# A change to a kernel

A Trainium2 kernel in raw Bass. Each change is traced through the code before it is run; then its result is given, and at the end why.

## The inputs

From the reference program:

~~~python
D_MODEL = 1024
BATCH = 1
SEQ = 256
DEPTH = 1
DEC_BATCH = 8
DEC_SEQ = 8
PAST_LEN = 2048
PAGE_SIZE = 128
CHUNK = 128
A_GROUPS = 8
A_GROUP_DIM = D_MODEL // 8
A_WIDTH = A_GROUPS * A_GROUP_DIM
POOL_WINDOWS = (2, 4, 8, 16)
POOL_GROUPS = len(POOL_WINDOWS)
POOL_GROUP_DIM = D_MODEL // 8
POOL_WIDTH = POOL_GROUPS * POOL_GROUP_DIM
POOL_HIST = max(POOL_WINDOWS) - 1
MEM_LEN = 256
MEM_HEADS = 4
MEM_HEAD_DIM = D_MODEL // 8
MEM_WIDTH = MEM_HEADS * MEM_HEAD_DIM
N_BRANCHES = 3
OFF_P = 2 * A_WIDTH
OFF_Q = OFF_P + POOL_WIDTH
OFF_G = OFF_Q + MEM_WIDTH
C_IN = OFF_G + N_BRANCHES * D_MODEL
N_EXPERTS = 32
TOP_K = 4
D_FF = D_MODEL
SWIGLU_LIMIT = 7.0
SWIGLU_ALPHA = 1.702
EXPERT_BLOCK = 128
LN_EPS = 1e-5
DN_ALPHA = (2 * DEPTH) ** 0.25
DN_BETA = (8 * DEPTH) ** -0.25
kernel_name = 'gated_hybrid_chunkmlp_pool_memattn_moe'
~~~

The reference program's inputs, by name, type and shape:

~~~text
x_prompt: float32 [1, 256, 1024]
x_sample: float32 [8, 8, 1024]
state_pool: float32 [1, 8, 15, 512]
cache_mem_k: float32 [1, 8, 256, 4, 128]
cache_mem_v: float32 [1, 8, 256, 4, 128]
mem_prompt: float32 [1, 256, 1024]
w_in: float32 [1, 1024, 6144]
b_in: float32 [1, 6144]
ln_v_g: float32 [1, 1024]
ln_v_b: float32 [1, 1024]
w_s: float32 [1, 8, 128, 128]
b_s: float32 [1, 8, 128]
w_a_out: float32 [1, 1024, 1024]
w_pool: float32 [1, 4, 128, 128]
ls_pool: float32 [1, 512]
w_b_out: float32 [1, 512, 1024]
w_mk: float32 [1, 1024, 512]
w_mv: float32 [1, 1024, 512]
w_m_out: float32 [1, 512, 1024]
w_o: float32 [1, 1024, 1024]
ln1_g: float32 [1, 1024]
ln1_b: float32 [1, 1024]
w_r: float32 [1, 1024, 32]
b_r: float32 [1, 32]
w1: float32 [1, 32, 1024, 2048]
b1: float32 [1, 32, 2048]
w2: float32 [1, 32, 1024, 1024]
b2: float32 [1, 32, 1024]
ln2_g: float32 [1, 1024]
ln2_b: float32 [1, 1024]
~~~

## The kernel

This version passes the check below. Parts that the changes do not touch are left out, as marked.

~~~python
from contextlib import ExitStack
import concourse.bass as bass
from concourse import mybir
F32 = mybir.dt.float32
F32R = mybir.dt.float32r
BF16 = mybir.dt.bfloat16
I32 = mybir.dt.int32
ALU = mybir.AluOpType
ACT = mybir.ActivationFunctionType
AX = mybir.AxisListType
# ... lines 11 to 16 stand in the diff
GA = 8
HEADS, MEM = 4, 256
PG, HIST = 4, 15
WINDOWS = [2, 4, 8, 16]
NE, TOPK = 32, 4
CAP = 64
PASSES = T // CAP
SCALE = float(P) ** -0.5
# ... lines 25 to 33 left out
TILE_ORDER = (2, 0, 1)
# ... lines 35 to 76 left out
def build(nc, a, o):
    ctx = ExitStack()
    with ctx:
        def sem(name):
            return ctx.enter_context(nc.semaphore(name))
# ... lines 82 to 87 left out
        def at(name, shape, off, dt=F32):
            return nc.alloc_sbuf_tensor_at(name, shape, dt, offset=off)
# ... lines 90 to 108 left out
        yacc = at("yacc", [P, 3, D], rX)
# ... lines 110 to 121 left out
        rD = region(10240)
# ... lines 123 to 128 left out
        bvb = at("bvb", [P, 2, D], rE)
# ... lines 130 to 136 left out
        b2x = at("b2x", [3 * NE, D], rE + 8192)
        x_hi = at("x_hi", [P, 3, D], rE, F32R)
        ln2 = at("ln2", [P, 2, D], rE + 12288)
        b2s = at("b2s", [3 * NE, D], rE + 20480, BF16)
        rF = region(10240)
        qT = at("qT", [P, HEADS, T], rF)
# ... lines 143 to 148 stand in the diff
        Pp = at("Pp", [P, HEADS, 2, MEM], rG)
        pout = at("pout", [P, PG * P], rG)
        ln1 = at("ln1", [P, 2, D], rG)
        gm, sg, lin = (at(n, [P, 512], rG + 2048 * i) for i, n in enumerate(("gm", "sg", "lin")))
# ... lines 153 to 161 left out
        act_s = at("act_s", [P, 512], rJ + 4096)
        actT = at("actT", [P, 4, 2, CAP], rJ + 6144)
        pickT = at("pickT", [P, T], rJ + 8192)
# ... lines 165 to 173 left out
        ident = small("ident", [P, P])
# ... lines 175 to 194 left out
        wr = small("wr", [P, KD, NE])
        brb = small("brb", [P, NE])
        mx = small("mx", [P, 10])
        nmx = small("nmx", [P, 10])
# ... lines 199 to 204 stand in the diff
        lg = small("lg", [P, 3, NE])
        top8 = small("top8", [P, 3, 8])
        gt = at("gt", [P, 3, NE], rH)
        eq = at("eq", [P, 3, NE], rH + 384)
# ... lines 209 to 218 left out
        ps = ctx.enter_context(nc.psum_tensor("ps", [P, 8, 512], F32))
        slot_full = [sem(f"slot_full{i}") for i in range(HR)]
        big_full = [sem(f"big_full{i}") for i in range(BIGS)]
        spare_full = sem("spare_full")
        slot_free = sem("slot_free")
        bank_full = [sem(f"bank_full{i}") for i in range(8)]
        bank_free = [sem(f"bank_free{i}") for i in range(8)]
        x_in = [sem(f"x_in{tt}") for tt in range(3)]
        bias_in, vparam_in, const_in, ws_in, hist_in, ln_in, b1_in, b2_in = (sem(n) for n in (
            "bias_in", "vparam_in", "const_in", "ws_in", "hist_in", "ln_in", "b1_in", "b2_in"))
        cv_out, mkv_out, pout_out, hist_out, y_out = (sem(n) for n in (
            "cv_out", "mkv_out", "pout_out", "hist_out", "y_out"))
        consts, ops_pool, ops_dve = sem("consts"), sem("ops_pool"), sem("ops_dve")
        first_low = sem("first_low")
        w_high, w_low, x_high, mem_high, a_high, a_low, o_high, yb_high, h_high, h_low = (sem(n) for n in (
            "w_high", "w_low", "x_high", "mem_high", "a_high", "a_low", "o_high", "yb_high", "h_high", "h_low"))
        gb1_in, ones_ready, wr_ready, rt_bias = (sem(n) for n in ("gb1_in", "ones_ready", "wr_ready", "rt_bias"))
        v_norm, wsT_ready, a_ready = (sem(n) for n in ("v_norm", "wsT_ready", "a_ready"))
# ... lines 237 to 243 stand in the diff
            "lg_ready", "ge_ready", "mask_ready", "ebias_ready", "npass_ready"))
        slots_moved, pick_ready, sel_ready, pickg_ready, pickT_turned, pickT_ready = (sem(n) for n in (
            "slots_moved", "pick_ready", "sel_ready", "pickg_ready", "pickT_turned", "pickT_ready"))
        x_halved, x_split, rows_done, rows_copied = (sem(n) for n in (
            "x_halved", "x_split", "rows_done", "rows_copied"))
        xg_done, xg_ready, up_done, gm_ready, lin_ready = (sem(n) for n in (
            "xg_done", "xg_ready", "up_done", "gm_ready", "lin_ready"))
        sg_ready, act_ready, act_turned, actT_ready = (sem(n) for n in (
            "sg_ready", "act_ready", "act_turned", "actT_ready"))
        last_done, last_added = sem("last_done"), sem("last_added")
        y_done, y_left_out, y_right_out, part_done, part_added = (sem(n) for n in (
            "y_done", "y_left_out", "y_right_out", "part_done", "part_added"))
        def bank(*key):
            return ps[:, TILES[key] % 8, :]
# ... lines 258 to 287 left out
        BIAS = {k: v // P for k, v in OFF.items()}
        LS_COL = 48
        def source(kind, i):
# ... lines 291 to 299 left out
            w = {"mk": "w_mk", "mv": "w_mv", "wa": "w_a_out", "wo": "w_o"}[kind]
            return wcols(a[w], 256 * i)
        block = ctx.enter_context(nc.Block())
        def gate_used(n):
# ... lines 304 to 311 stand in the diff
            link(nc.vector.scalar_tensor_tensor(out=v, in0=v, scalar=mv[r, tt, 0:1], in1=g[r, c],
                                                op0=ALU.subtract, op1=ALU.mult))
            return nc.vector.scalar_tensor_tensor(out=v, in0=v, scalar=rstd[r, tt:tt + 1], in1=b[r, c],
                                                  op0=ALU.mult, op1=ALU.add)
        def turned(copy, tt, h):
            m = ROWS[tt]
            copy(x1T[:, 4 * h:4 * h + 4, P * tt:P * tt + m],
                 bank("x1T", tt, h)[:, 0:4 * m].rearrange("p (k t) -> p k t", k=4)).then_inc(*frees("x1T", tt, h))
        @block.sync
        def _(sp):
            slots = list(SLOTS)
            for m in range(2):
                sp.dma_start(x[:, m, :], a["x_prompt"][P * m:P * m + P, :]).then_inc(x_in[m], 16)
            sp.dma_start(x[0:64, 2, :], a["x_sample"]).then_inc(x_in[2], 16)
            for n, key in enumerate(slots):
                if n >= HR:
                    sp.wait_ge(*full(*last_use(*slots[n - HR])))
# ... lines 329 to 331 left out
                if n == 2:
                    for i, row in enumerate((a["ln_v_g"], a["ln_v_b"])):
                        sp.dma_start(bvb[:, i, :], rows(row)).then_inc(vparam_in, 16)
                elif n == HR - 1:
                    sp.dma_start(wsr[:, :, :], a["w_s"].rearrange("g t s -> t g s")).then_inc(ws_in, 16)
                    sp.dma_start(bsb[:, :, :].rearrange("p g t -> p (g t)"),
                                 rows(a["b_s"].rearrange("g t -> (g t)"))).then_inc(const_in, 16)
                    sp.dma_start(wpool[:, :, :], a["w_pool"].rearrange("g c d -> c g d")).then_inc(const_in, 16)
                    sp.dma_start(wr[:, :, :].rearrange("p (j k) e -> p j k e", k=2),
                                 a["w_r"].rearrange("(j p k) e -> p j k e", p=P, k=2)).then_inc(const_in, 16)
                    sp.dma_start(brb[:, :], rows(a["b_r"])).then_inc(const_in, 16)
            def load(e, par, j):
# ... lines 344 to 349 left out
                dst, full_sem = big[:, n, :], big_full[n]
                if par and j == BIGS - 1:
                    dst, full_sem = spare[:, :], spare_full
                sp.dma_start(dst, src).then_inc(full_sem, 16)
            def last(q, e, par):
                sp.wait_ge(y_done, q * NE + e - 1)
                load(bass.ds(e, 1), par, BIGS - 1)
            def others(q, e, par):
                before = q * NE + e - 1
                for j in range(BIGS - 1):
                    if j == W1_BIGS - 1:
                        sp.wait_ge(up_done, before + 1)
                    else:
                        sp.wait_ge(slot_free, before * FREED + (j if j < W1_BIGS else j - 1) + 1)
                    load(bass.ds(e, 1), par, j)
            sp.wait_ge(*full(*last_use("wm", 1)))
            for j in range(2):
                load(slice(0, 1), 0, j)
            sp.wait_ge(*full(*last_use("wo", 0)))
            load(slice(0, 1), 0, 2)
            sp.wait_ge(ebias_ready, 1)
            load(slice(1, 2), 1, BIGS - 1)
            sp.wait_ge(*full(*last_use("wo", 2)))
            load(slice(0, 1), 0, 3)
            sp.wait_ge(*full(*last_use("wo", 3)))
# ... lines 375 to 386 left out
            sp.wait_ge(npass_ready, 1)
            passes = sp.value_load(npass[0:1, 0:1], min_val=1, max_val=PASSES)
            with sp.If(passes > 1):
                with sp.Fori(1, passes) as q:
                    with sp.Fori(1, PAIRS + 1) as i:
# ... lines 392 to 404 stand in the diff
            def link(ins):
                n[0] += 1
                ins.then_inc(ops_pool, 1)
                pool.wait_ge(ops_pool, n[0])
            def select(out, op, fill, base, pattern, mult):
                return pool.affine_select(out=out, in_=out, compare_op=op, fill=fill, base=base,
                                          pattern=pattern, channel_multiplier=mult)
            link(pool.memset(ident[:, :], 0.0))
            select(ident[:, :], ALU.not_equal, 1.0, 0, [[-1, P]], 1).then_inc(consts, 1)
# ... lines 414 to 436 left out
            def lows(*keys):
                for key in keys:
                    pool.wait_ge(w_high, SPLITS.index(key) + 1)
# ... lines 440 to 445 left out
            pool.tensor_tensor(channels(ring_lo[:, 0, :], 1), channels(ring[:, 0, :], 1),
                               channels(w_hi[:, 0, :], 1).bitcast(F32), ALU.subtract).then_inc(w_low, 1)
# ... lines 448 to 458 left out
            for m in range(2):
                pool.wait_ge(*copied("mv", m))
            pool.dma_start(o["mv"].rearrange("(m p) c -> p m c", m=2), mvp[:, :, :]).then_inc(mkv_out, 16)
# ... lines 462 to 475 left out
            for i, w in enumerate(("ln1_g", "ln1_b", "ln2_g", "ln2_b")):
                pool.dma_start((ln1, ln2)[i // 2][:, i % 2, :], rows(a[w])).then_inc(ln_in, 16)
# ... lines 478 to 484 left out
            def right_half(nth, buf, tt, g, b):
                r, c = slice(0, ROWS[tt]), slice(HALF, D)
                pool.wait_ge(right_normal, nth)
                link(pool.tensor_tensor(buf[r, tt, c], buf[r, tt, c], g[r, c], ALU.mult))
                return pool.tensor_tensor(buf[r, tt, c], buf[r, tt, c], b[r, c], ALU.add)
            pool.wait_ge(x_halved, 1)
# ... lines 491 to 498 stand in the diff
            pool.wait_ge(hist_out, 16)
        @block.scalar
        def _(act):
# ... lines 502 to 504 left out
            act.activation(stats[:, 0, 0, :], ident[:, 0:6], ACT.Gelu_apprx_tanh)
            def high(*key):
                i = SPLITS.index(key)
# ... lines 508 to 510 left out
                act.copy(w_hi[:, i % 2, :], slot(*key)).then_inc(w_high, 1)
            def high_after(*key):
                high(*SPLITS[SPLITS.index(key) + 2])
            for k in range(KD):
                act.wait_ge(*full("xT", k))
                act.copy(xT_hi[:, k, :], bank("xT", k)[:, 0:T]).then_inc(x_high, 1)
            act.wait_ge(w_high, 1)
            high("v", 1)
            def root(nth, tt):
                r = slice(0, ROWS[tt])
                act.wait_ge(var_ready, nth)
                act.activation(rstd[r, tt:tt + 1], rstd[r, tt:tt + 1], ACT.Sqrt).then_inc(std_ready, 1)
            def normal_right(nth, buf, tt, done):
                r = slice(0, ROWS[tt])
                act.wait_ge(rstd_ready, nth)
                act.activation(buf[r, tt, HALF:D], buf[r, tt, HALF:D], ACT.Identity, bias=shift[r, tt:tt + 1],
                               scale=rstd[r, tt:tt + 1]).then_inc(done, 1)
            act.wait_ge(*copied("bias", 0))
            for c in range(KD):
                act.wait_ge(*full("v", c))
                act.activation(vT[:, c, :], bank("v", c)[:, 0:T], ACT.Gelu_apprx_tanh,
                               bias=bT[:, BIAS["v"] + c:BIAS["v"] + c + 1]).then_inc(*frees("v", c))
                if c % 2:
                    high_after("v", c // 2)
            for c in range(KD):
                act.wait_ge(*full("u", c))
                act.activation(uT[:, c, :], bank("u", c)[:, 0:T], ACT.Gelu_apprx_tanh,
                               bias=bT[:, BIAS["u"] + c:BIAS["u"] + c + 1]).then_inc(*frees("u", c))
# ... lines 539 to 552 left out
            for g in range(GA):
                act.wait_ge(a_ready, g + 1)
                act.copy(aT_hi[:, g, :], uT[:, g, :]).then_inc(a_high, 1)
# ... lines 556 to 558 left out
            for i in range(2):
                act.wait_ge(*full("mkp", i))
                act.copy(mkp[:, i, :], bank("mkp", i)).then_inc(*frees("mkp", i))
            for h in range(HEADS):
                act.wait_ge(*full("q", h))
                act.activation(qT[:, h, :], bank("q", h)[:, 0:T], ACT.Identity,
                               bias=bT[:, BIAS["q"] + h:BIAS["q"] + h + 1]).then_inc(*frees("q", h))
                if h % 2:
                    high_after("q", h // 2)
            for g in range(PG):
                act.wait_ge(*full("p", g))
                act.activation(pcur[:, g, :], bank("p", g)[:, 0:T], ACT.Identity,
                               bias=bT[:, BIAS["p"] + g:BIAS["p"] + g + 1]).then_inc(*frees("p", g))
            for h in range(HEADS):
                act.wait_ge(sm_max, h + 1)
                for lt in range(2):
                    j = 2 * h + lt
                    ins = act.activation(Pp[:, h, lt, :], bank("sc", h)[:, lt * MEM:(lt + 1) * MEM], ACT.Exp,
                                         bias=nmx[:, j:j + 1], scale=SCALE, accum_out=ssum[:, j:j + 1])
                ins.then_inc(*frees("sc", h))
            for hp in range(2):
# ... lines 580 to 584 left out
                act.activation(Ps[:, hp, :], bank("ss", hp)[:, 0:MEM], ACT.Exp, bias=nmx[:, 8 + hp:9 + hp],
                               scale=SCALE, accum_out=ssum[:, 8 + hp:9 + hp]).then_inc(*frees("ss", hp))
            for kind, h in (("pt", 0), ("pt", 1), ("o", 0), ("pt", 2), ("o", 1), ("pt", 3), ("o", 2), ("o", 3)):
# ... lines 588 to 591 left out
                else:
                    act.copy(oT_hi[:, h, 0:SEQ], bank("o", h)[:, 0:SEQ]).then_inc(o_high, 1)
            act.wait_ge(*full("sv", 0))
            act.copy(sov[:, 0, :], bank("sv", 0)).then_inc(*frees("sv", 0))
            for i in range(2):
                high_after("p", i)
            def gate(kind, c, n):
# ... lines 599 to 601 left out
                act.activation(gbuf[:, n % 4, :], bank(kind, c)[:, 0:T], ACT.Sigmoid,
                               bias=bT[:, BIAS[kind] + c:BIAS[kind] + c + 1]).then_inc(*frees(kind, c))
# ... lines 604 to 608 left out
            for g in range(PG):
                act.wait_ge(*full("yb", g))
                act.activation(ybT_hi[:, g, :], bank("yb", g)[:, 0:T], ACT.Copy,
                               scale=bT[:, LS_COL + g:LS_COL + g + 1]).then_inc(yb_high, 1)
            for gk, wk, first in (("gB", "wb", KD), ("gM", "wm", 2 * KD)):
                for i in range(2):
# ... lines 615 to 618 left out
                    if wk == "wm":
                        for c in range(4 * i, 4 * i + 4):
                            act.wait_ge(h_added, KD + c + 1)
                            act.copy(hT_hi[:, c, :], hT[:, c, :]).then_inc(h_high, 1)
# ... lines 623 to 625 left out
            def halve(tt):
                r = slice(0, ROWS[tt])
                act.wait_ge(x1_left, TILE_ORDER.index(tt) + 1)
                act.wait_ge(x1_right, TILE_ORDER.index(tt) + 1)
                act.copy(x_hi[r, tt, :], x[r, tt, :]).then_inc(x_halved, 1)
# ... lines 631 to 644 left out
            def rows_gathered(g, h):
                act.wait_ge(rows_done, 2 * g + h + 1)
                act.copy(xrow[:, HALF * h:HALF * h + HALF], ps[:, XG + h, :]).then_inc(rows_copied, 1)
            def gathered(g, h):
                act.wait_ge(xg_done, 2 * g + h + 1)
                for k in range(4 * h, 4 * h + 4):
                    ins = act.activation(xg[:, k, :, :].rearrange("p e c -> p (e c)"),
                                         ps[:, XG + h, P * (k % 4):P * (k % 4) + P], ACT.Identity,
                                         bias=gb1[:, 1, k:k + 1], scale=gb1[:, 0, k:k + 1])
                ins.then_inc(xg_ready, 1)
            def pair(q, i):
                for par in range(2):
                    e = (q * NE + 2 * i) + par
# ... lines 658 to 668 stand in the diff
            for h in range(2):
                rows_gathered(0, h)
            for h in range(2):
# ... lines 672 to 677 stand in the diff
            act.wait_ge(npass_ready, 1)
            passes = act.value_load(npass[0:1, 0:1], min_val=1, max_val=PASSES)
            with act.If(passes > 1):
                with act.Fori(1, passes) as q:
                    for h in range(2):
                        rows_gathered(q * (PAIRS + 1), h)
                    for h in range(2):
# ... lines 685 to 695 stand in the diff
            def link(ins):
                n[0] += 1
                ins.then_inc(ops_dve, 1)
                dve.wait_ge(ops_dve, n[0])
            def moments(tt, parts, nth):
                r = slice(0, ROWS[tt])
                link(dve.bn_aggr(mv[r, tt, :], stats[r, tt, 0:parts, :].rearrange("p c s -> p (c s)")))
                dve.tensor_scalar(rstd[r, tt:tt + 1], mv[r, tt, 1:2], EPS, None, ALU.add).then_inc(var_ready, 1)
            def normal_left(tt):
                v = x[0:ROWS[tt], tt, 0:HALF]
                return dve.tensor_scalar(v, v, mv[0:ROWS[tt], tt, 0:1], rstd[0:ROWS[tt], tt:tt + 1],
                                         ALU.subtract, ALU.mult)
            def inverse(tt, nth):
                r = slice(0, ROWS[tt])
                dve.wait_ge(std_ready, nth)
                link(dve.reciprocal(rstd[r, tt:tt + 1], rstd[r, tt:tt + 1]))
                dve.tensor_scalar(shift[r, tt:tt + 1], mv[r, tt, 0:1], rstd[r, tt:tt + 1], -1.0,
                                  ALU.mult, ALU.mult).then_inc(rstd_ready, 1)
# ... lines 714 to 725 left out
            dve.tensor_tensor(channels(ring_lo[:, 0, :], 0), channels(ring[:, 0, :], 0),
                              channels(w_hi[:, 0, :], 0).bitcast(F32), ALU.subtract).then_inc(first_low, 1)
            dve.wait_ge(*full("bias", 0))
            dve.tensor_copy(bT[:, :], bank("bias", 0)[:, 0:52]).then_inc(*frees("bias", 0))
# ... lines 730 to 757 left out
            for nth, tt in enumerate(TILE_ORDER):
                inverse(tt, 1 + nth)
                norm_half(link, vn, tt, 0, bvb[:, 0, :], bvb[:, 1, :])
                norm_half(link, vn, tt, 1, bvb[:, 0, :], bvb[:, 1, :]).then_inc(v_norm, 1)
# ... lines 762 to 765 left out
            for i in range(4):
                dve.wait_ge(mem_high, i + 1)
                two = slice(2 * i, 2 * i + 2)
                dve.tensor_tensor(memT_lo[:, two, :], bank("mem", i).rearrange("p (k m) -> p k m", k=2),
                                  memT_hi[:, two, :].bitcast(F32), ALU.subtract).then_inc(*frees("mem", i))
            dve.wait_ge(*full("bd", 0))
            dve.tensor_tensor(bd[:, :, :], bank("bd", 0)[0:64, :].rearrange("p (g t) -> p g t", g=GA),
                              bdmask[:, :, :].rearrange("p b t -> p (b t)").unsqueeze(1)
                              .broadcast_to([NB * LS, GA, NB * LS]), ALU.mult).then_inc(*frees("bd", 0))
# ... lines 775 to 779 left out
            for g in range(GA):
# ... lines 781 to 793 left out
                dve.tensor_tensor(uT[:, g, :], uT[:, g, :], tmp, ALU.mult).then_inc(a_ready, 1)
# ... lines 795 to 797 left out
            for i in range(2):
                dve.wait_ge(*full("mv", i))
                dve.tensor_copy(mvp[:, :, 256 * i:256 * i + 256], bank("mv", i).rearrange("p (m n) -> p m n", m=2))\
                   .then_inc(*frees("mv", i))
            link(dve.memset(qmask[:, :, :], 0.0))
            def row_max(j, w, scores):
                link(dve.tensor_reduce(mx[:, j:j + w], scores, AX.X, ALU.max))
                dve.tensor_scalar(nmx[:, j:j + w], mx[:, j:j + w], -SCALE, None, ALU.mult).then_inc(sm_max, 1)
# ... lines 806 to 820 left out
            def o_lower(h):
                dve.wait_ge(o_high, h + 1)
                dve.tensor_tensor(oT_lo[:, h, 0:SEQ], bank("o", h)[:, 0:SEQ], oT_hi[:, h, 0:SEQ].bitcast(F32),
                                  ALU.subtract).then_inc(*frees("o", h))
# ... lines 825 to 932 left out
            for g, w in (("gB", "wb"), ("gM", "wm")):
# ... lines 934 to 936 left out
                for c in range(KD):
# ... lines 938 to 942 left out
                    dve.tensor_tensor(hT[:, c, :], hT[:, c, :], gbuf[:, c % 4, :], ALU.add).then_inc(h_added, 1)
# ... lines 944 to 946 left out
            dve.wait_ge(ln_in, 64)
            dve.wait_ge(*full("rb", 0))
            dve.tensor_tensor(brb[:, :], bank("rb", 0)[:, 0:NE], brb[:, :], ALU.add).then_inc(*frees("rb", 0))
            for s, tt in TOKEN_ORDER:
# ... lines 951 to 963 left out
                if s + n_slots == 4:
                    nth = TILE_ORDER.index(tt)
# ... lines 966 to 973 left out
            for tt in TILE_ORDER:
                r = slice(0, ROWS[tt])
                if tt < 2:
                    dve.wait_ge(x_halved, TILE_ORDER.index(tt) + 1)
# ... lines 978 to 980 left out
                dve.tensor_tensor(lg[r, tt, :], bank("rt", tt)[r, 0:NE], brb[r, :], ALU.add).then_inc(*frees("rt", tt))
# ... lines 982 to 995 left out
            dve.tensor_tensor(mask[:, :, :], gt[:, :, :], eq[:, :, :], ALU.add).then_inc(mask_ready, 1)
# ... lines 997 to 1016 left out
                dve.tensor_copy(sel[:, par, :], selcol[:, bass.ds(e, 1)].broadcast_to([3 * NE, CAP]))\
                   .then_inc(sel_ready, 1)
            def right_output(e, par):
# ... lines 1020 to 1030 stand in the diff
                picks(i + 1)
                for par in range(2):
                    for tt in range(3):
                        r = slice(0, ROWS[tt])
                        ins = dve.tensor_scalar(pickg[r, tt, par, :], slotj[r, :],
                                                slotv[r, tt, bass.ds(2 * i + par, 1)],
                                                gates[r, tt, bass.ds(2 * i + par, 1)], ALU.is_equal, ALU.mult)
# ... lines 1038 to 1049 stand in the diff
                for par in range(2):
                    e = 2 * n + par
                    dve.wait_ge(up_done, e + 1)
                    dve.tensor_scalar(gm[:, :], ps[:, GB, :], SW_LIMIT, None, ALU.min).then_inc(gm_ready, 1)
                    dve.tensor_scalar(lin[:, :], ps[:, LB, :], -SW_LIMIT, SW_LIMIT, ALU.max, ALU.min)\
                       .then_inc(lin_ready, 1)
                    dve.wait_ge(lin_ready, e + 1)
                    dve.wait_ge(sg_ready, e + 1)
                    dve.scalar_tensor_tensor(out=act_s[:, :], in0=lin[:, :], scalar=1.0, in1=sg[:, :],
                                             op0=ALU.add, op1=ALU.mult).then_inc(act_ready, 1)
# ... lines 1060 to 1067 stand in the diff
                right_output(2 * n + 1, 1)
            dve.wait_ge(pout_out, 32)
            picks(0)
            for par in range(2):
                choose(par, par)
            link(dve.tensor_scalar(late[:, :], thr[:, :], cmax[:, 0:1], None, ALU.is_lt))
            link(dve.tensor_reduce(cmax[:, 1:2], late[:, :], AX.X, ALU.add))
            dve.tensor_scalar(npass[:, :], cmax[:, 1:2], 1.0, None, ALU.add).then_inc(npass_ready, 1)
            dve.wait_ge(npass_ready, 1)
            dve.wait_ge(ge_ready, 1)
            link(dve.tensor_tensor(ge[:, :, :], ge[:, :, :], mask[:, :, :], ALU.mult))
            link(dve.tensor_reduce(gsum[:, :], ge[:, :, :], AX.X, ALU.add))
            link(dve.reciprocal(gsum[:, :], gsum[:, :]))
            link(dve.tensor_tensor(gates[:, :, 0:NE], ge[:, :, :], gsum[:, :].unsqueeze(2).broadcast_to([P, 3, NE]),
                                   ALU.mult))
            pair(0, 0, first=True)
            with dve.Fori(1, PAIRS) as i:
                pair(0, i)
            passes = dve.value_load(npass[0:1, 0:1], min_val=1, max_val=PASSES)
            with dve.If(passes > 1):
                with dve.Fori(1, passes) as q:
                    dve.wait_ge(rows_done, q * (2 * PAIRS + 2))
                    dve.tensor_scalar(slotv[:, 0:2, 0:NE], slotv[:, 0:2, 0:NE], -float(CAP), None, ALU.add)
                    dve.tensor_scalar(slotv[0:64, 2, 0:NE], slotv[0:64, 2, 0:NE], -float(CAP), None, ALU.add)\
                       .then_inc(slots_moved, 1)
                    dve.wait_ge(slots_moved, q)
# ... lines 1094 to 1119 stand in the diff
                if TILES[key] >= 8:
                    pe.wait_ge(bank_free[TILES[key] % 8], TILES[key] // 8)
                return bank(*key)
            def contract(out, pairs):
                last = len(pairs) - 1
                for k, (lhsT, rhs) in enumerate(pairs):
                    ins = pe.matmul(out, lhsT, rhs, start=(k == 0), stop=(k == last))
                return ins
            def to_channels(kind, c, rhs, nk=KD):
                per_slot = SLOT // nk // P
                key = kind, c // per_slot
                cols = slice(P * (c % per_slot), P * (c % per_slot) + P)
                hi, lo = parts(*key, k=nk)
                out = opens(kind, c)[:, 0:T]
                for step, (w, x_part) in enumerate(((hi, 0), (hi, 1), (lo, 0))):
                    if (kind, c, step) == ("v", 0, 2):
                        pe.wait_ge(first_low, 1)
                    else:
                        pe.wait_ge(w_low if step == 2 else w_high, SPLITS.index(key) + 1)
                    for k in range(nk):
                        if (kind, c) == ("v", 0) and step < 2:
                            pe.wait_ge(*((x_high, k + 1), copied("xT", k))[step])
# ... lines 1142 to 1144 left out
            def to_tokens(kind, srcT, high, low):
# ... lines 1146 to 1149 left out
                for s, tt in TOKEN_ORDER:
# ... lines 1151 to 1153 left out
                    for j, sj in enumerate(ss):
# ... lines 1155 to 1158 left out
                        for n, (step, k) in enumerate(order):
                            if k == 0:
                                pe.wait_ge(w_high if step < 2 else w_low, SPLITS.index((kind, sj)) + 1)
                            if (s, tt) == (0, 0):
                                pe.wait_ge((high, low, high)[step], k + 1)
# ... lines 1164 to 1177 left out
            pe.transpose(opens("bias", 0)[:, 0:52], brow[:, :], ident[0:52, 0:52]).then_inc(*fills("bias", 0))
# ... lines 1179 to 1212 left out
            for i in range(2):
                w, out = parts("mk", i), opens("mk", i)
                for hh in range(2):
                    for step, (wp, mp) in enumerate(((0, 0), (0, 1), (1, 0))):
                        pe.wait_ge(w_low if wp else w_high, SPLITS.index(("mk", i)) + 1)
# ... lines 1218 to 1229 left out
            for i in range(2):
                w, out = parts("mv", i), opens("mv", i)
                for m in range(2):
                    for step, (wp, mp) in enumerate(((0, 0), (0, 1), (1, 0))):
                        pe.wait_ge(w_low if wp else w_high, SPLITS.index(("mv", i)) + 1)
# ... lines 1235 to 1237 left out
                ins.then_inc(*fills("mv", i))
# ... lines 1239 to 1279 left out
            for kind, h in (("pt", 0), ("pt", 1), ("o", 0), ("pt", 2), ("o", 1), ("pt", 3), ("o", 2), ("o", 3)):
# ... lines 1281 to 1288 left out
                else:
                    pe.wait_ge(*copied("pt", h))
                    for m in range(2):
                        pe.wait_ge(*copied("mv", m))
# ... lines 1293 to 1356 left out
            for key in [key for key in TILES if key[0] in ("x1T", "rt")]:
                tt = key[1]
                m, nth = ROWS[tt], TILE_ORDER.index(tt) + 1
                out = opens(*key)
                if key[0] == "x1T":
                    pe.wait_ge((x1_left, x1_right)[key[2]], nth)
# ... lines 1363 to 1386 left out
            def gather_rows(g, h):
                pe.wait_ge(pick_ready, g + 1)
                contract(ps[:, XG + h, :],
                         [(pick[0:ROWS[tt], tt, :, :].rearrange("p e s -> p (e s)"),
                           part[0:ROWS[tt], tt, HALF * h:HALF * h + HALF])
                          for tt in range(3) for part in (x_hi, x_lo)]).then_inc(rows_done, 1)
            def gather_turn(g, h):
                pe.wait_ge(rows_copied, 2 * g + h + 1)
                for k in range(4):
                    c = HALF * h + 2 * P * (k // 2)
                    every_other = xrow[:, c:c + 2 * P].rearrange("s (p k) -> s k p", k=2)[:, k % 2, :]
                    ins = pe.transpose(ps[:, XG + h, P * k:P * k + P], every_other, ident[:, :])
                ins.then_inc(xg_done, 1)
            def up_bias(n, par):
                pe.wait_ge(sel_ready, 2 * n + par + 1)
# ... lines 1402 to 1417 stand in the diff
                for par in range(2):
                    e = 2 * n + par
                    if par == 0:
                        pe.wait_ge(xg_ready, 2 * g + 1)
                    for k in range(KD):
                        w1_big, kk = EXPERT_BIGS[k // 2], k % 2
                        if k == KD // 2:
                            if par == 0:
                                pe.wait_ge(xg_ready, 2 * g + 2)
# ... lines 1427 to 1429 left out
                            for dh in range(2):
                                pe.matmul(ps[CAP * dh:CAP * dh + CAP, YB, :], sel[:, par, :],
                                          b2s[:, 512 * dh:512 * dh + 512], start=True, stop=False)
                        if kk == 0:
                            pe.wait_ge(big_full[w1_big], 16 * (e + 1))
                        for p, (b, hh) in enumerate(UP_PARTS):
                            ins = pe.matmul(ps[CAP * hh:CAP * hh + CAP, b, :], xg[:, k, par, :],
                                            big[:, w1_big, SLOT * kk + 512 * p:SLOT * kk + 512 * p + 512],
                                            start=False, stop=(k == KD - 1))
                        if kk == 1:
                            ins.then_inc(slot_free if k < KD - 1 else up_done, 1)
                        if par == 0 and not first and 1 <= k <= 4:
# ... lines 1442 to 1464 stand in the diff
                        w2_big = EXPERT_BIGS[W1_BIGS + j]
                        w = big[:, w2_big, :]
                        if j == 0:
# ... lines 1468 to 1474 left out
                        for kk in range(4):
                            for dh in range(2):
                                ins = pe.matmul(ps[CAP * dh:CAP * dh + CAP, YB, :], actT[:, kk, j, :],
                                                w[:, kk, 512 * dh:512 * dh + 512], start=False,
# ... lines 1479 to 1490 left out
            with pe.Fori(1, PAIRS) as i:
                pair(0, i)
            pe.wait_ge(npass_ready, 1)
            passes = pe.value_load(npass[0:1, 0:1], min_val=1, max_val=PASSES)
            with pe.If(passes > 1):
                with pe.Fori(1, passes) as q:
                    pe.wait_ge(xg_ready, q * (2 * PAIRS + 2))
                    for h in range(2):
                        gather_rows(q * (PAIRS + 1), h)
                    for h in range(2):
                        gather_turn(q * (PAIRS + 1), h)
                    with pe.Fori(0, PAIRS) as i:
                        pair(q, i)
# ... lines 1504 to 1515 stand in the diff
_OUTS = [('y_p', (SEQ, D), (1, SEQ, D)), ('y_s', (NB * LS, D), (NB, LS, D)),
         ('pool_p', (HIST, 512), (1, 1, HIST, 512)), ('pool_s', (NB, HIST, 512), (1, NB, HIST, 512)),
         ('mk', (MEM, 512), (1, 1, MEM, HEADS, P)), ('mv', (MEM, 512), (1, 1, MEM, HEADS, P)),
         ('cv', (NB * LS, D), (1, NB, LS, D))]
def kernel(**inputs):
# ... lines 1521 to 1525 left out
    arrays, ins, outs = {}, {}, {}
    for name in _INS:
        v = _np.ascontiguousarray(inputs[name])
        v = v.reshape(-1, D) if name == 'x_sample' else v.reshape(v.shape[1:])
        arrays[f"in_{name}"] = v
        ins[name] = nc.dram_tensor(f"in_{name}", v.shape, _mybir.dt.from_np(v.dtype), kind="ExternalInput").ap()
# ... lines 1532 to 1536 left out
~~~

## The check

Each version is built for the chip and then run in the instruction-level simulator with its race detector on. The run must end, and the outputs must be finite and agree with the reference within bounds. A version can fail by a data race, a semaphore race, a deadlock, NaN or inf, wrong values, a read of memory that it has not written, or a refusal by the build. The simulator fills memory that was never written with NaN and refuses most reads of bytes that still belong to an earlier tile.

## Change 1, to the kernel above

~~~diff
--- before.py
+++ after.py
@@ -11,6 +11,7 @@
 P = 128
 D = 1024
 KD = D // P
+HALF = D // 2
 SEQ, NB, LS = 256, 8, 8
 T = SEQ + NB * LS
 ROWS = [128, 128, 64]
@@ -143,6 +144,8 @@
         oT_hi = at("oT_hi", [P, HEADS, T], rF + 5120, F32R)
         sov = at("sov", [P, 2, HEADS * P], rF)
         b1s = at("b1s", [3 * NE, 2 * D], rF, BF16)
+        g2s = at("g2s", [P, HALF], rF + 8192)
+        b2ln = at("b2ln", [P, HALF], rD + 7168)
         ypair = at("ypair", [P, D], rF + 4096)
         rG = region(8192)
         wsr = at("wsr", [P, GA, P], rG)
@@ -199,6 +202,7 @@
         ssum = small("ssum", [P, 10])
         rsum = small("rsum", [P, 10])
         stats = small("stats", [P, 3, 4, 6])
+        y2 = x[:, 2, 0:HALF]
         mv = small("mv", [P, 3, 2])
         rstd = small("rstd", [P, 3])
         shift = small("shift", [P, 3])
@@ -237,7 +241,7 @@
         var_ready, std_ready, rstd_ready = sem("var_ready"), sem("std_ready"), sem("rstd_ready")
         sm_max, sm_done, qmask_ready, d_ready, h_added = (sem(n) for n in (
             "sm_max", "sm_done", "qmask_ready", "d_ready", "h_added"))
-        yacc_ready = sem("yacc_ready")
+        norm2_ready = sem("norm2_ready")
         x1_left, x1_right, y_left, y_right, right_normal = (sem(n) for n in (
             "x1_left", "x1_right", "y_left", "y_right", "right_normal"))
         lg_ready, ge_ready, mask_ready, ebias_ready, npass_ready = (sem(n) for n in (
@@ -304,8 +308,9 @@
             return copied("wa", n) if n < KD else (h_added, n - KD + 1)
         GB, LB, XG, AT, YB, O0, ST = 0, 1, 2, 4, 5, 6, 7
         PAIRS = NE // 2
+        LAST_PARTS = (4, 0, 1, 2, 3)
+        LAST_BANKS = (GB, LB, AT, O0, ST)
         UP_PARTS = [(GB, 0), (GB, 1), (LB, 0), (LB, 1)]
-        HALF = D // 2
         def norm_half(link, buf, tt, side, g, b):
             r, c = slice(0, ROWS[tt]), slice(HALF * side, HALF * side + HALF)
             v = buf[r, tt, c]
@@ -392,13 +397,17 @@
                         for par in range(2):
                             others(q, 2 * i - 2 + par, par)
                             last(q, 2 * i - 2 + par, par)
-            for tt in range(3):
-                sp.wait_ge(y_left, tt + 1)
-                if tt < 2:
-                    sp.wait_ge(y_right, tt + 1)
-                dst = o["y_p"][P * tt:P * tt + P, :] if tt < 2 else o["y_s"]
-                sp.dma_start(dst, yacc[0:ROWS[tt], tt, :]).then_inc(y_out, 16)
-            sp.wait_ge(y_out, 48)
+            sp.wait_ge(y_left, 1)
+            for h in range(2):
+                sp.dma_start(o["y_s"][:, HALF * h:HALF * h + HALF], y2[64 * h:64 * h + 64, :]).then_inc(y_out, 16)
+            sp.wait_ge(y_left, 2)
+            sp.wait_ge(y_right, 1)
+            sp.dma_start(o["y_p"][0:P, :], yacc[:, 0, :]).then_inc(y_out, 16)
+            for h in range(2):
+                sp.wait_ge(y_left, 3 + h)
+                sp.dma_start(o["y_p"][P:2 * P, HALF * h:HALF * h + HALF],
+                             yacc[:, 1, HALF * h:HALF * h + HALF]).then_inc(y_out, 16)
+            sp.wait_ge(y_out, 80)
         @block.gpsimd
         def _(pool):
             n = [0]
@@ -491,8 +500,7 @@
             pool.wait_ge(*full(*last_use("wo", 3)))
             pool.tensor_tensor(x_lo[0:64, 2, :], x[0:64, 2, :], x_hi[0:64, 2, :].bitcast(F32), ALU.subtract)\
                 .then_inc(x_split, 1)
-            for tt in range(2):
-                right_half(1 + tt, yacc, tt, ln2[:, 0, :], ln2[:, 1, :]).then_inc(y_right, 1)
+            right_half(1, yacc, 0, ln2[:, 0, :], ln2[:, 1, :]).then_inc(y_right, 1)
             pool.wait_ge(cv_out, 16)
             pool.wait_ge(mkv_out, 32)
             pool.wait_ge(pout_out, 32)
@@ -658,11 +666,11 @@
                     act.wait_ge(gm_ready, e + 1)
                     act.activation(sg[:, :], gm[:, :], ACT.Silu, scale=SW_ALPHA).then_inc(sg_ready, 1)
                     rows_gathered(q * (PAIRS + 1) + i + 1, par)
-                    if par == 1:
-                        gathered(q * (PAIRS + 1) + i + 1, 0)
                     act.wait_ge(act_turned, e + 1)
                     act.activation(actT[:, :, :, :], ps[:, AT, :].rearrange("p (c h s) -> p c h s", c=4, h=2),
                                    ACT.Copy, scale=1.0 / SW_ALPHA).then_inc(actT_ready, 1)
+                    if par == 1:
+                        gathered(q * (PAIRS + 1) + i + 1, 0)
                     act.wait_ge(y_done, e + 1)
                     act.copy(ypair[CAP * par:CAP * par + CAP, 0:512], ps[0:CAP, YB, :]).then_inc(y_left_out, 1)
                 gathered(q * (PAIRS + 1) + i + 1, 1)
@@ -672,6 +680,11 @@
                 gathered(0, h)
             act.wait_ge(lg_ready, 1)
             act.activation(ge[:, :, :], ge[:, :, :], ACT.Exp).then_inc(ge_ready, 1)
+            act.wait_ge(ln_in, 64)
+            for i, to in enumerate((g2s, b2ln)):
+                for h in range(2):
+                    r = slice(64 * h, 64 * h + 64)
+                    act.copy(to[r, :], ln2[r, i, HALF * h:HALF * h + HALF]).then_inc(norm2_ready, 1)
             pair(0, 0)
             with act.Fori(1, PAIRS) as i:
                 pair(0, i)
@@ -685,11 +698,12 @@
                         gathered(q * (PAIRS + 1), h)
                     with act.Fori(0, PAIRS) as i:
                         pair(q, i)
-            root(7, 0)
-            root(8, 1)
-            normal_right(7, yacc, 0, right_normal)
-            root(9, 2)
-            normal_right(8, yacc, 1, right_normal)
+            root(7, 2)
+            root(8, 0)
+            act.wait_ge(rstd_ready, 7)
+            act.activation(yacc[:, 0, HALF:D], yacc[:, 0, HALF:D], ACT.Identity, bias=shift[:, 0:1],
+                           scale=rstd[:, 0:1]).then_inc(right_normal, 1)
+            root(9, 1)
         @block.vector
         def _(dve):
             n = [0]
@@ -1020,11 +1034,11 @@
                 row = CAP * par
                 dve.wait_ge(y_done, e + 1)
                 dve.tensor_copy(ypair[row:row + CAP, HALF:D], ps[CAP:2 * CAP, YB, :]).then_inc(y_right_out, 1)
+            def total(t):
+                return y2 if t == 4 else yacc[:, t // 2, HALF * (t % 2):HALF * (t % 2) + HALF]
             def add_part(m, t):
-                tt, dh = t // 2, t % 2
-                y = yacc[0:ROWS[tt], tt, 512 * dh:512 * dh + 512]
-                dve.wait_ge(part_done, 6 * m + t + 1)
-                dve.tensor_tensor(y, ps[0:ROWS[tt], O0 + t % 2, :], y, ALU.add).then_inc(part_added, 1)
+                dve.wait_ge(part_done, 5 * m + t + 1)
+                dve.tensor_tensor(total(t), ps[:, O0 + t % 2, :], total(t), ALU.add).then_inc(part_added, 1)
             def pair(q, i, first=False):
                 n = q * PAIRS + i
                 dve.wait_ge(rows_done, 2 * (q * (PAIRS + 1) + i + 1))
@@ -1038,12 +1052,13 @@
                 ins.then_inc(pickg_ready, 1)
                 if first:
                     dve.wait_ge(x_split, 3)
-                    for tt in range(3):
+                    for tt in (2, 0, 1):
                         r = slice(0, ROWS[tt])
                         link(dve.scalar_tensor_tensor(out=yacc[r, tt, :], in0=x[r, tt, :], scalar=ALPHA,
                                                       in1=ln1[r, 0, :], op0=ALU.mult, op1=ALU.mult))
                         link(dve.scalar_tensor_tensor(out=yacc[r, tt, :], in0=ln1[r, 1, :], scalar=ALPHA,
                                                       in1=yacc[r, tt, :], op0=ALU.mult, op1=ALU.add))
+                    dve.tensor_copy(y2[64:P, :], yacc[0:64, 2, HALF:D])
                 if not first:
                     for t in range(4):
                         add_part(n - 1, t)
@@ -1060,8 +1075,7 @@
                     choose(2 * i + par + 2, par)
                     if par == 0:
                         if not first:
-                            for t in (4, 5):
-                                add_part(n - 1, t)
+                            add_part(n - 1, 4)
                         right_output(e, 0)
                 dve.wait_ge(pickT_turned, n + 1)
                 dve.tensor_copy(pickT[:, :], ps[:, ST, 0:T]).then_inc(pickT_ready, 1)
@@ -1094,26 +1108,39 @@
                     picks(0)
                     with dve.Fori(0, PAIRS) as i:
                         pair(q, i)
-            for t in range(6):
-                tt, dh = t // 2, t % 2
-                y = yacc[0:ROWS[tt], tt, 512 * dh:512 * dh + 512]
-                dve.wait_ge(last_done, t + 1)
-                dve.tensor_tensor(y, ps[0:ROWS[tt], O0 + t % 2, :], y, ALU.add).then_inc(last_added, 1)
-            dve.wait_ge(last_added, 6)
-            for step in (0, 1, (0,), 2, (1,), (2,)):
-                tt = step[0] if isinstance(step, tuple) else step
-                r = slice(0, ROWS[tt])
-                if step == tt:
-                    for c in range(2):
-                        ins = dve.bn_stats(stats[r, tt, c, :], yacc[r, tt, HALF * c:HALF * c + HALF])
-                    link(ins)
-                    moments(tt, 2, 7 + tt)
-                else:
-                    inverse(tt, 7 + tt)
-                    ins = norm_half(link, yacc, tt, 0, ln2[:, 0, :], ln2[:, 1, :])
-                    if tt == 2:
-                        ins = norm_half(link, yacc, tt, 1, ln2[:, 0, :], ln2[:, 1, :])
-                    ins.then_inc(y_left, 1)
+            def last_add(t):
+                nth = LAST_PARTS.index(t) + 1
+                dve.wait_ge(last_done, nth)
+                dve.tensor_tensor(total(t), ps[:, LAST_BANKS[t], :], total(t), ALU.add).then_inc(last_added, 1)
+                dve.wait_ge(last_added, nth)
+            def spread_stats(tt):
+                for h in range(2):
+                    last_add(2 * tt + h)
+                    ins = dve.bn_stats(stats[:, tt, h, :], total(2 * tt + h))
+                link(ins)
+                moments(tt, 2, 7 + tt)
+            def left(tt):
+                norm_half(link, yacc, tt, 0, ln2[:, 0, :], ln2[:, 1, :]).then_inc(y_left, 1)
+            last_add(4)
+            link(dve.bn_stats(stats[:, 2, 0, :], y2))
+            link(dve.tensor_copy(stats[0:64, 2, 1, :], stats[64:P, 2, 0, :]))
+            moments(2, 2, 7)
+            spread_stats(0)
+            dve.wait_ge(std_ready, 7)
+            link(dve.reciprocal(rstd[0:64, 2:3], rstd[0:64, 2:3]))
+            dve.tensor_copy(rstd[64:P, 2:3], rstd[0:64, 2:3])
+            link(dve.tensor_copy(mv[64:P, 2, :], mv[0:64, 2, :]))
+            inverse(0, 8)
+            dve.wait_ge(norm2_ready, 4)
+            link(dve.scalar_tensor_tensor(out=y2, in0=y2, scalar=mv[:, 2, 0:1], in1=g2s[:, :],
+                                          op0=ALU.subtract, op1=ALU.mult))
+            dve.scalar_tensor_tensor(out=y2, in0=y2, scalar=rstd[:, 2:3], in1=b2ln[:, :],
+                                     op0=ALU.mult, op1=ALU.add).then_inc(y_left, 1)
+            spread_stats(1)
+            left(0)
+            inverse(1, 9)
+            left(1)
+            norm_half(link, yacc, 1, 1, ln2[:, 0, :], ln2[:, 1, :]).then_inc(y_left, 1)
         @block.tensor
         def _(pe):
             def opens(*key):
@@ -1402,16 +1429,23 @@
                 for p, (b, hh) in enumerate(UP_PARTS):
                     pe.matmul(ps[CAP * hh:CAP * hh + CAP, b, :], sel[:, par, :], b1s[:, 512 * p:512 * p + 512],
                               start=True, stop=False)
+            def part(out, t):
+                tt, dh = t // 2, t % 2
+                if tt < 2:
+                    return pe.matmul(out, pickT[:, P * tt:P * tt + P], ypair[:, HALF * dh:HALF * dh + HALF],
+                                     start=True, stop=True)
+                for dh in range(2):
+                    ins = pe.matmul(out[64 * dh:64 * dh + 64, :], pickT[:, 2 * P:T],
+                                    ypair[:, HALF * dh:HALF * dh + HALF], start=True, stop=True)
+                return ins
             def combine_part(m, t):
-                tt, dh = t // 2, t % 2
                 if t == 0:
                     pe.wait_ge(pickT_ready, m + 1)
                     pe.wait_ge(y_left_out, 2 * m + 2)
                     pe.wait_ge(y_right_out, 2 * m + 2)
                 if t >= 2:
-                    pe.wait_ge(part_added, 6 * m + t - 1)
-                pe.matmul(ps[0:ROWS[tt], O0 + t % 2, :], pickT[:, P * tt:P * tt + ROWS[tt]],
-                          ypair[:, 512 * dh:512 * dh + 512], start=True, stop=True).then_inc(part_done, 1)
+                    pe.wait_ge(part_added, 5 * m + t - 1)
+                part(ps[:, O0 + t % 2, :], t).then_inc(part_done, 1)
             def pair(q, i, first=False):
                 n = q * PAIRS + i
                 g = q * (PAIRS + 1) + i
@@ -1442,23 +1476,23 @@
                             combine_part(n - 1, k - 1)
                     gather_rows(g + 1, par)
                     if par == 0 and not first:
-                        for t in (4, 5):
-                            combine_part(n - 1, t)
+                        combine_part(n - 1, 4)
                     if par == 1:
                         gather_turn(g + 1, 0)
+                    pe.wait_ge(act_ready, e + 1)
+                    for c in range(4):
+                        every_fourth = act_s[:, :].rearrange("s (p k) -> s k p", k=4)[:, c, :]
+                        ins = pe.transpose(ps[:, AT, P * c:P * c + P], every_fourth, ident[:, :])
+                    ins.then_inc(act_turned, 1)
+                    if par == 1:
                         pe.wait_ge(pickg_ready, n + 1)
                         if not first:
-                            pe.wait_ge(part_added, 6 * n)
+                            pe.wait_ge(part_added, 5 * n)
                         for tt in range(3):
                             ins = pe.transpose(ps[:, ST, P * tt:P * tt + ROWS[tt]],
                                                pickg[0:ROWS[tt], tt, :, :].rearrange("p e s -> p (e s)"),
                                                ident[0:ROWS[tt], 0:ROWS[tt]])
                         ins.then_inc(pickT_turned, 1)
-                    pe.wait_ge(act_ready, e + 1)
-                    for c in range(4):
-                        every_fourth = act_s[:, :].rearrange("s (p k) -> s k p", k=4)[:, c, :]
-                        ins = pe.transpose(ps[:, AT, P * c:P * c + P], every_fourth, ident[:, :])
-                    ins.then_inc(act_turned, 1)
                     up_bias(n + par, 1 - par)
                     pe.wait_ge(actT_ready, e + 1)
                     for j in range(2):
@@ -1504,12 +1538,8 @@
             pe.wait_ge(pickT_ready, passes * PAIRS)
             pe.wait_ge(y_left_out, passes * NE)
             pe.wait_ge(y_right_out, passes * NE)
-            for t in range(6):
-                tt, dh = t // 2, t % 2
-                if t >= 2:
-                    pe.wait_ge(last_added, t - 1)
-                pe.matmul(ps[0:ROWS[tt], O0 + t % 2, :], pickT[:, P * tt:P * tt + ROWS[tt]],
-                          ypair[:, 512 * dh:512 * dh + 512], start=True, stop=True).then_inc(last_done, 1)
+            for t in LAST_PARTS:
+                part(ps[:, LAST_BANKS[t], :], t).then_inc(last_done, 1)
 _INS = ['x_prompt', 'x_sample', 'state_pool', 'cache_mem_k', 'cache_mem_v', 'mem_prompt', 'w_in', 'b_in', 'ln_v_g',
         'ln_v_b', 'w_s', 'b_s', 'w_a_out', 'w_pool', 'ls_pool', 'w_b_out', 'w_mk', 'w_mv', 'w_m_out', 'w_o', 'ln1_g',
         'ln1_b', 'w_r', 'b_r', 'w1', 'b1', 'w2', 'b2', 'ln2_g', 'ln2_b']
~~~

### Trace

1. Hunks in order.
- `HALF` moves to module level.
- New tiles: `g2s` at rF+8192 and `b2ln` at rD+7168, 2048 bytes each. `y2` is the view `x[:, 2, 0:HALF]`.
- `yacc_ready` becomes `norm2_ready`. `LAST_PARTS` and `LAST_BANKS` are added.
- SP: output DMAs rearranged, `y_out` 80.
- Pool: one `right_half` instead of two.
- ACT: `gathered(...,0)` moves after `actT`, ln2 copies are added, and the tail roots are reordered.
- DVE: `total`, five parts per pair, a `y2` copy and a new tail.
- PE: `part`, counts of 5, `act_s` transposes moved before the pickT ones, last parts in five banks.

2. Is there room for `g2s`? The rF tiles are `qT` (0..5120), `oT_hi` (5120..10240), `sov`, `b1s` (0..4096) and `ypair` (4096..8192). `g2s` takes 8192..10240, exactly the end of the 10240-byte region. Only `oT_hi` overlaps it. ACT writes `g2s` after `lg_ready`, which follows the router matmuls on PE. Those come after the matmuls that read `oT_hi`, and the Trainium skill's TensorE page says matmuls complete in program order. Closed.

3. `b2ln` occupies rD 7168..9216 of 10240. The other rD tiles are in left-out lines, so their overlap cannot be decided; nothing printed places a late tile there.

4. Who writes `g2s` and `b2ln`? `act.wait_ge(ln_in, 64)` covers four DMAs of 16. For h=0, partitions 0..63 take ln2 columns 0..511; for h=1, partitions 64..127 take columns 512..1023. Input and output partitions agree, and there are four increments of `norm2_ready`. DVE waits for 4. `ln2` occupies rE 12288..20480, clear of `x_hi` (0..12288) and `b2s` (20480 on), and was already live to the tail.

5. Does `y2` hold the residual? `yacc` is at rX, and the in-place pattern (`out=yacc`, `in0=x`) with a wait on `x_split` 3 points to `x` at the same offset; the line for `x` is left out. On that reading `y2[0:64]` is already yacc columns 0..511 of tile 2. `dve.tensor_copy(y2[64:P, :], yacc[0:64, 2, HALF:D])` fills the upper half after linked operations, and x tile 2 loads only 64 rows. The copy has no link of its own. Its first reader is `add_part(0, 4)` in pair 1, after DVE waits on its own later `lin_ready`, and after PE's chain. Closed. One input moving from partition 0 to 64 is not a two-input quadrant case.

6. Part counts. Pair m has t=0..4 in banks 6,7,6,7,6. For t=2 the wait is 5m+1, the add of t=0; for t=4 it is 5m+3, the add of t=2. For m=0 these are 1,2,3; for m=7, 36,37,38. DVE waits 5m+t+1. Before the transposes into ST (bank 7), PE waits `part_added` 5n: n=1 gives 5, n=15 gives 75, all parts of m≤n-1. Then t=0 of the next combine waits `pickT_ready`, which also frees bank 7. PE skips part 5, and DVE skips it too. Consistent.

7. Is the split t=4 product legal? Two matmuls with `start=True` write partitions 0..63 and 64..127 of one bank. The PSUM page of the Trainium skill says a first matmul clears the bank over the quadrants written, so the second leaves the first's bits alone. Each is a 64-column stationary operand and a 512-column moving operand. Both land before the single increment on the second. DVE's add covers 128 rows, matching `y2`.

8. Could the moved PE and ACT lines form a cycle? Run par 1. PE: `gather_rows(g+1,1)`, `gather_turn(g+1,0)` (needs `rows_copied` 2(g+1)+1, given by ACT in par 0), wait `act_ready`, transposes, `act_turned`, wait `pickg_ready` n+1 and `part_added` 5n, pickT transposes, `up_bias`, wait `actT_ready`. ACT: `sg`, `rows_gathered(...,1)`, wait `act_turned`, actT, then `gathered(...,0)`, whose `xg_done` PE raised earlier, then `y_done`. DVE: pickg came before the loop, `add_part(n-1,4)` is in par 0, then act_s, `choose`, wait `pickT_turned`. Every wait is met by an earlier instruction elsewhere. `xg` for the next pair is overwritten after `gm_ready` of par 1, hence after the up matmuls. No cycle.

9. Are the last banks free? t=4 goes to ST (7): PE has waited for the final `pickT_ready`. t=0 and t=1 go to GB and LB: DVE's reads preceded `act_ready`, and only PE's own leftover `up_bias` sits there; `start=True` replaces it on all quadrants. t=2 uses AT: the last `actT_ready` was awaited. t=3 uses bank 6: `part_added` 5n was awaited in the last pair. The removed `last_added` wait on PE is not needed, as all five banks differ. DVE takes 4,0,1,2,3 with `nth` 1..5, the same order, and never a bank PE still writes.

10. Tail counters. Previous `var_ready`, `std_ready` and `rstd_ready` are at 6, from the old numbers 7..9. `moments` runs for tiles 2,0,1, giving 7,8,9; ACT's roots are (7,2),(8,0),(9,1). DVE waits `std_ready` 7 after `spread_stats(0)`, then `inverse(0, 8)`. Tile 2 raises no `rstd_ready`, so `inverse(0)` makes it 7, which ACT awaits before its right-half activation. `root(9,1)` follows, and its `var_ready` 9 comes later from DVE without depending on ACT beyond 7. `right_normal` 1 feeds Pool; no second use remains. No hang.

11. Values for tile 2. `bn_stats` over 128 rows, then the upper rows' statistics are copied to slot 1 of the lower rows, linked before `bn_aggr` over two parts. The reciprocal is linked; the copies to `rstd[64:P]` and `mv[64:P]` follow, the second linked. Does the unlinked rstd copy reach the last `y2` operation? The Trainium skill warns that DRAIN does not make a same-engine read safe, but the linked mv copy comes after it, and `inverse(0)` adds another linked operation, as does the linked first `y2` step. The formula (y-mean)*g*rstd+b agrees.

12. Outputs. `y_left`: 1 for y2, 2 for `left(0)`, 3 and 4 for tile 1's halves. SP waits 1, 2 with `y_right` 1, then 3 and 4. Five DMAs give 80. The y_s halves come from partitions 0..63 and 64..127, the right columns. Tile 0's right half is ACT then Pool, disjoint from DVE's left half.

13. Forecast: no fault follows from the printed lines. The riskiest new access is `y2[64:P]`, closed by the copy in the first pair and the later DVE waits; unseen occupants of rD and the unprinted `x` offset leave some doubt. A pass is expected.

Verdict before the run: it passes the check (chance of passing: 82 in 100).

### Result

The version read memory that it had not written, or went out of bounds.

~~~text
RuntimeError: Attempt to read data for sbuf tensor x_59 (id: 16) accessed memory that's potentially conflicting with
  - yacc_60 (line 90, 
~~~

## Trying a fix

The message, cut after "line 90, ", says that a read through `x_59` touched bytes now in conflict with `yacc_60`. Change 1 adds `y2 = x[:, 2, 0:HALF]`, a view of the older tile. `yacc` stands at rX and `x` very likely does too, though its line is left out. In the first pair the linked operations write `yacc[0:64, 2, :]`, so columns 0..511 of the lower 64 rows pass to `yacc`. Later `total(4)` hands `y2` to `add_part(0, 4)`, which reads those sums under the name `x`. The bytes hold the wanted values, but the owner has changed. The repair must name them through `yacc`, at the same address. Changing the one view also moves the tail's reads and the two `y_s` DMAs to `yacc`; a separate tile would need space and another copy.

~~~diff
--- before.py
+++ after.py
@@ -203,5 +203,5 @@
         rsum = small("rsum", [P, 10])
         stats = small("stats", [P, 3, 4, 6])
-        y2 = x[:, 2, 0:HALF]
+        y2 = yacc[:, 2, 0:HALF]
         mv = small("mv", [P, 3, 2])
         rstd = small("rstd", [P, 3])
~~~

Rows 0..63 of `y2` are then `yacc` columns 0..511, and the existing `tensor_copy` writes rows 64..127 through `yacc` before any read. Its source is columns 512..1023, so the operands do not overlap. The remaining reads of `x` in the loop precede the write of their own rows and columns. No count or space total changes. A second fault may hide in the late tile `b2ln`, whose rD neighbours are left out, or in the tail; a pass is likely. Chance of passing: 86 in 100.

The patched version stopped with an error in the simulator.

~~~text
RuntimeError: I-6201: start=True matmul into ps clears the has_written bits of its PSUM bank on partitions 0-127 while an accumulation group is still open there (no stop=True yet): that group's next start=False matmul would overwrite its partial sums instead of accumulating
~~~

### A second try, on top of the first

The first fault is gone; one that it hid now shows. The message says that a `start=True` matmul clears a bank on partitions 0-127 where a group is still open. In its last expert PE still runs `up_bias(n + par, 1 - par)`, whose four matmuls with `start=True, stop=False` open GB and LB on both 64-row halves for an expert that never comes when no further pass runs. `LAST_BANKS` sends t=0 to GB. LB at t=1 is the same slip. The bias is needed by a further pass, so the parts must move. XG and XG + 1 hold only closed groups: in the pairs `contract` stops its own, and the rest are transposes. ACT reads them, so PE must first await `xg_ready`: two before the pairs and two per pair make 2 * PAIRS + 2 per pass.

~~~diff
--- before.py
+++ after.py
@@ -310,5 +310,5 @@
         PAIRS = NE // 2
         LAST_PARTS = (4, 0, 1, 2, 3)
-        LAST_BANKS = (GB, LB, AT, O0, ST)
+        LAST_BANKS = (XG, XG + 1, AT, O0, ST)
         UP_PARTS = [(GB, 0), (GB, 1), (LB, 0), (LB, 1)]
         def norm_half(link, buf, tt, side, g, b):
@@ -1539,4 +1539,5 @@
             pe.wait_ge(y_left_out, passes * NE)
             pe.wait_ge(y_right_out, passes * NE)
+            pe.wait_ge(xg_ready, passes * (2 * PAIRS + 2))
             for t in LAST_PARTS:
                 part(ps[:, LAST_BANKS[t], :], t).then_inc(last_done, 1)
~~~

The five last parts now use banks 2, 3, 4, 6 and 7, all distinct and with no open group. The new wait is 34 per pass, the total that ACT raises, and its last `gathered` needs only transposes that PE has already issued, so no cycle arises. `last_add` takes its bank from the same tuple, so DVE follows. The tail's statistics and the left-out neighbours of `b2ln` in rD remain unproved; a pass is likely. Chance of passing: 84 in 100.

The patched version passed the check.

The run confirms that the view through `yacc` and banks XG and XG + 1 satisfy the check; the patched version was not run on a chip. Both edits quiet the check without changing values, provided that `x` and `yacc` start at the same address; the line that places `x` is left out. The bank message does not name the bank, and the matmul only by its number, I-6201: that it means GB is read from the printed lines, and the run with the parts moved agrees. The second `gather_turn` of a pair also stands in left-out lines, so that the new wait cannot hang rests on the printed wait for the same count in a further pass, and on the run. The `xg_ready` wait gives real order: ACT's last `gathered(..., 1)` reads XG + 1 after it has raised the last `y_left_out`. It also holds back t=4, which goes first and uses ST. Only t=0 and t=1 use XG and XG + 1, so the wait could stand between t=4 and t=0. "so the parts must move" is too strong: a closing `start=False, stop=True` matmul into each open group after the last pass might also have served (not run).

## Why change 1 failed

Two checker rules decide this. Most reads of a tile are refused where an overlapping tile has since taken the bytes; this comes from the message and the stated check. In its printed lines the passing kernel reads a tile of `x` only before writing it as `yacc`. If `x` and `yacc` start at the same address, a chip would read the same bytes, and there only the checker objects (not run).

The second rule comes from the other message: a `start=True` matmul may not clear a bank on quadrants where a group has had no `stop=True`. The Trainium skill's PSUM page gives the reason: the clearing covers the whole bank over the written quadrants, and a later matmul without the flag then overwrites. Before the change the last parts went to `O0 + t % 2`, banks 6 and 7, which `up_bias` does not open.

In this program no `start=False` matmul follows into GB or LB after the last parts. No partial sum that is still wanted is lost, and a chip would very likely give the same outputs (not run).

The trace in hindsight. Step 5 went wrong. It says "On that reading `y2[0:64]` is already yacc columns 0..511 of tile 2" and stops at where the bytes lie and when they arrive. It assumed that a name for the same address may be read like the name that wrote it. Asking who wrote partitions 0 to 63 under the name `x` between the residual loop and the first read of `y2` gives nobody.

Step 9 went wrong as well. It saw the "leftover `up_bias`" in GB and LB and accepted it because "`start=True` replaces it on all quadrants". That holds for the values, but it did not ask whether the groups had been stopped: the printed line has `start=True, stop=False`.

Step 13 then named `y2[64:P]` as the riskiest access. That half was written through `y2`; the lower half was the unsafe one. The counts in steps 6 and 10 recount correctly. Step 10 has one slip that does not bear on the failure: it says that `var_ready` 9 comes from DVE "without depending on ACT beyond 7", but `inverse(0, 8)` stands before `spread_stats(1)` and waits for `std_ready` 8. ACT raises that in `root(8, 0)`, before it waits for `rstd_ready` 7, so there is still no hang.

To carry over. When a change adds a view of a tile that shares bytes with another tile, check under which name each partition range was last written before the view's first read. When it moves a `start=True` matmul to another PSUM bank, check that every group open there on the quadrants it writes was stopped, as well as that its readers are done. Matching addresses, order and values are not by themselves enough for this checker.
